# Start-up phase: PE warm-up transposes, an earlier first token-tile transpose, and an early Sqrt table load on ScalarE

A Trainium2 kernel in raw Bass, reviewed for correctness before it was run.

## The reference

~~~python
import math
import jax, jax.numpy as jnp
from jax import lax
import numpy as np
D_MODEL = 2048
BATCH = 1
SEQ = 128
DEPTH = 1
DEC_BATCH = 1
DEC_SEQ = 512
PAST_LEN = 128
GRID_W = 64
D_RNN = 1024
RNN_BLOCKS = 8
RNN_BS = D_RNN // RNN_BLOCKS
CONV_W = 4
CONV_LEFT = 2
LRU_C = 8.0
N_HEADS = 8
HD = 64
VD = 2 * HD
QK_W = N_HEADS * 2 * HD
ATT_W = N_HEADS * VD
Q_BLOCK = 128
ROPE_BASE = 10000.0
ROPE_AXIS_DIM = HD // 2
N_EXPERTS = 16
D_EXPERT = 1024
EC_FACTOR = 2
EPS = 1e-6
IN_COLS = 2 * D_RNN + 2 * QK_W + ATT_W + 2 * D_MODEL
SPLITS = (D_RNN, 2 * D_RNN, 2 * D_RNN + QK_W, 2 * D_RNN + 2 * QK_W, 2 * D_RNN + 2 * QK_W + ATT_W)
kernel_name = 'hybrid_diffusion_rglru_diffattn_ec'
def rmsnorm(x, g):
    xf = x.astype(jnp.float32)
    r = xf * lax.rsqrt(jnp.mean(xf * xf, axis=-1, keepdims=True) + EPS)
    return (r * g.astype(jnp.float32)).astype(x.dtype)
def modulation(cvec, w_mod, b_mod):
    m = jax.nn.silu(cvec) @ w_mod + b_mod
    return m[..., None, :]
def centred_conv(x, w, b):
    n = x.shape[1]
    xp = jnp.pad(x, ((0, 0), (CONV_LEFT, CONV_W - 1 - CONV_LEFT), (0, 0)))
    out = xp[:, 0:n] * w[0]
    for tap in range(1, CONV_W):
        out = out + xp[:, tap:tap + n] * w[tap]
    return out + b
def block_diag(x, w, b):
    B, n, C = x.shape
    xb = x.reshape(B, n, RNN_BLOCKS, RNN_BS)
    y = jnp.einsum('bnki,kij->bnkj', xb, w.astype(x.dtype))
    return y.reshape(B, n, C) + b.astype(x.dtype)
def _lin_comb(left, right):
    a1, b1 = left
    a2, b2 = right
    return a1 * a2, a2 * b1 + b2
def rglru_bidir(xc, wr, br, wi, bi, lam, h0):
    xf = xc.astype(jnp.float32)
    ys = []
    finals = []
    for d, rev in ((0, False), (1, True)):
        r = jax.nn.sigmoid(block_diag(xf, wr[d], br[d]))
        i = jax.nn.sigmoid(block_diag(xf, wi[d], bi[d]))
        log_a = -LRU_C * r * jax.nn.softplus(-lam[d].astype(jnp.float32))
        a = jnp.exp(log_a)
        bterm = jnp.sqrt(-jnp.expm1(2.0 * log_a)) * (i * xf)
        ca, cb = lax.associative_scan(_lin_comb, (a, bterm), reverse=rev, axis=1)
        h = ca * h0[:, d, None, :].astype(jnp.float32) + cb
        ys.append(h)
        finals.append(h[:, 0] if rev else h[:, -1])
    y = ys[0] + ys[1]
    return y.astype(xc.dtype), jnp.stack(finals, axis=1)
def axial_rope(n):
    rows = n // GRID_W
    row = jnp.repeat(jnp.arange(rows), GRID_W).astype(jnp.float32)
    col = jnp.tile(jnp.arange(GRID_W), rows).astype(jnp.float32)
    inv = ROPE_BASE ** (-jnp.arange(0, ROPE_AXIS_DIM, 2, dtype=jnp.float32) / ROPE_AXIS_DIM)
    ang = jnp.concatenate([row[:, None] * inv, col[:, None] * inv], axis=-1)
    return jnp.cos(ang), jnp.sin(ang)
def apply_rope(x, cos, sin):
    cos = cos[None, :, None, None, :].astype(x.dtype)
    sin = sin[None, :, None, None, :].astype(x.dtype)
    x1 = x[..., :HD // 2]
    x2 = x[..., HD // 2:]
    return jnp.concatenate([x1 * cos - x2 * sin, x2 * cos + x1 * sin], axis=-1)
def diff_attn(q, k, v, lam):
    s = jnp.einsum('bqhcd,bkhcd->bhcqk', q, k).astype(jnp.float32) * (HD ** -0.5)
    p = jax.nn.softmax(s, axis=-1)
    pd = p[:, :, 0] - lam * p[:, :, 1]
    return jnp.einsum('bhqk,bkhd->bqhd', pd.astype(v.dtype), v)
def blocked_diff_attn(q, k, v, lam):
    B, n = q.shape[0], q.shape[1]
    nb = n // Q_BLOCK
    qb = q.reshape(B, nb, Q_BLOCK, N_HEADS, 2, HD).swapaxes(0, 1)
    ob = lax.map(lambda qi: diff_attn(qi, k, v, lam), qb)
    return ob.swapaxes(0, 1).reshape(B, n, N_HEADS, VD)
def token_mixer(h, lp, layer_idx, h0, ctx_k, ctx_v, rope):
    B, n, _ = h.shape
    proj = h @ lp['w_in']
    xr, gr, q, k, v, gates = jnp.split(proj, SPLITS, axis=-1)
    xc = centred_conv(xr, lp['conv_w'], lp['conv_b'])
    y, h_fin = rglru_bidir(xc, lp['lru_wr'], lp['lru_br'], lp['lru_wi'], lp['lru_bi'], lp['lru_lam'], h0)
    out_a = (y * jax.nn.gelu(gr)) @ lp['w_a_out']
    q = q.reshape(B, n, N_HEADS, 2, HD)
    k = k.reshape(B, n, N_HEADS, 2, HD)
    v = v.reshape(B, n, N_HEADS, VD)
    lam_init = 0.8 - 0.6 * math.exp(-0.3 * layer_idx)
    lam = (jnp.exp(jnp.sum(lp['lam_q1'].astype(jnp.float32) * lp['lam_k1'].astype(jnp.float32)))
           - jnp.exp(jnp.sum(lp['lam_q2'].astype(jnp.float32) * lp['lam_k2'].astype(jnp.float32)))
           + lam_init)
    if ctx_k is None:
        o = diff_attn(q, k, v, lam)
    else:
        q = apply_rope(q, *rope)
        k = apply_rope(k, *rope)
        k_all = jnp.concatenate([ctx_k.astype(k.dtype), k], axis=1)
        v_all = jnp.concatenate([ctx_v.astype(v.dtype), v], axis=1)
        o = blocked_diff_attn(q, k_all, v_all, lam)
    o = rmsnorm(o, lp['g_sub']) * (1.0 - lam_init)
    out_b = o.reshape(B, n, ATT_W) @ lp['w_b_out']
    ga, gb = jnp.split(jax.nn.sigmoid(gates), 2, axis=-1)
    out = (ga * out_a + gb * out_b) @ lp['w_o']
    return out, k.reshape(B, n, N_HEADS, 2 * HD), v, h_fin
def expert_choice_ffn(h, w_router, w_gate, w_up, w_down):
    B, n, D = h.shape
    cap = EC_FACTOR * n // N_EXPERTS
    aff = jax.nn.softmax((h @ w_router).astype(jnp.float32), axis=-1)
    vals, idx = lax.top_k(aff.swapaxes(1, 2), cap)
    xs = jax.vmap(lambda hb, ib: hb[ib])(h, idx)
    hid = jax.nn.silu(jnp.einsum('becd,edf->becf', xs, w_gate)) * jnp.einsum('becd,edf->becf', xs, w_up)
    ye = jnp.einsum('becf,efd->becd', hid, w_down) * vals[..., None].astype(h.dtype)
    return jax.vmap(lambda ib, yb: jnp.zeros((n, D), yb.dtype).at[ib.reshape(-1)].add(yb.reshape(-1, D)))(idx, ye)
def trunk_layer(x, mod, lp, layer_idx, h0, ctx_k, ctx_v, rope):
    sh1, sc1, g1, sh2, sc2, g2 = jnp.split(mod, 6, axis=-1)
    h = rmsnorm(x, lp['g_pre1']) * (1 + sc1) + sh1
    t, k, v, h_fin = token_mixer(h, lp, layer_idx, h0, ctx_k, ctx_v, rope)
    x = x + g1 * rmsnorm(t, lp['g_post1'])
    h = rmsnorm(x, lp['g_pre2']) * (1 + sc2) + sh2
    f = expert_choice_ffn(h, lp['w_router'], lp['w_e_gate'], lp['w_e_up'], lp['w_e_down'])
    x = x + g2 * rmsnorm(f, lp['g_post2'])
    return x, k, v, h_fin
def setup_inputs(seed: int = 0) -> dict:
    key = jax.random.key(seed)
    ks = jax.random.split(key, 40)
    f32 = jnp.float32
    def nrm(i, shape, scale):
        return jax.random.normal(ks[i], shape, f32) * scale
    u = jax.random.uniform(ks[39], (DEPTH, 2, D_RNN), f32, 0.9, 0.999)
    return {
        'x_prompt': nrm(0, (BATCH, SEQ, D_MODEL), 1.0),
        'x_sample': nrm(1, (DEC_BATCH, DEC_SEQ, D_MODEL), 1.0),
        'cache_k': nrm(2, (DEC_BATCH, DEPTH, PAST_LEN, N_HEADS, 2 * HD), 1.0),
        'cache_v': nrm(3, (DEC_BATCH, DEPTH, PAST_LEN, N_HEADS, VD), 1.0),
        'state_rnn': nrm(4, (DEC_BATCH, DEPTH, 2, D_RNN), 0.5),
        'c': nrm(5, (DEC_BATCH, D_MODEL), 1.0),
        'c_ctx': nrm(6, (D_MODEL,), 1.0),
        'w_mod': nrm(7, (DEPTH, D_MODEL, 6 * D_MODEL), 0.5 * D_MODEL ** -0.5),
        'b_mod': nrm(8, (DEPTH, 6 * D_MODEL), 0.01),
        'g_pre1': 1.0 + nrm(9, (DEPTH, D_MODEL), 0.05),
        'g_post1': 1.0 + nrm(10, (DEPTH, D_MODEL), 0.05),
        'g_pre2': 1.0 + nrm(11, (DEPTH, D_MODEL), 0.05),
        'g_post2': 1.0 + nrm(12, (DEPTH, D_MODEL), 0.05),
        'w_in': nrm(13, (DEPTH, D_MODEL, IN_COLS), D_MODEL ** -0.5),
        'conv_w': nrm(14, (DEPTH, CONV_W, D_RNN), 0.5),
        'conv_b': nrm(15, (DEPTH, D_RNN), 0.01),
        'lru_wr': nrm(16, (DEPTH, 2, RNN_BLOCKS, RNN_BS, RNN_BS), RNN_BS ** -0.5),
        'lru_br': nrm(17, (DEPTH, 2, D_RNN), 0.01),
        'lru_wi': nrm(18, (DEPTH, 2, RNN_BLOCKS, RNN_BS, RNN_BS), RNN_BS ** -0.5),
        'lru_bi': nrm(19, (DEPTH, 2, D_RNN), 0.01),
        'lru_lam': jnp.log(u) - jnp.log1p(-u),
        'lam_q1': nrm(20, (DEPTH, HD), 0.1),
        'lam_k1': nrm(21, (DEPTH, HD), 0.1),
        'lam_q2': nrm(22, (DEPTH, HD), 0.1),
        'lam_k2': nrm(23, (DEPTH, HD), 0.1),
        'g_sub': 1.0 + nrm(24, (DEPTH, VD), 0.05),
        'w_a_out': nrm(25, (DEPTH, D_RNN, D_MODEL), D_RNN ** -0.5),
        'w_b_out': nrm(26, (DEPTH, ATT_W, D_MODEL), ATT_W ** -0.5),
        'w_o': nrm(27, (DEPTH, D_MODEL, D_MODEL), D_MODEL ** -0.5),
        'w_router': nrm(28, (DEPTH, D_MODEL, N_EXPERTS), D_MODEL ** -0.5),
        'w_e_gate': nrm(29, (DEPTH, N_EXPERTS, D_MODEL, D_EXPERT), D_MODEL ** -0.5),
        'w_e_up': nrm(30, (DEPTH, N_EXPERTS, D_MODEL, D_EXPERT), D_MODEL ** -0.5),
        'w_e_down': nrm(31, (DEPTH, N_EXPERTS, D_EXPERT, D_MODEL), D_EXPERT ** -0.5),
    }
def reference(x_prompt, x_sample, cache_k, cache_v, state_rnn, c, c_ctx, w_mod, b_mod,
              g_pre1, g_post1, g_pre2, g_post2, w_in, conv_w, conv_b, lru_wr, lru_br,
              lru_wi, lru_bi, lru_lam, lam_q1, lam_k1, lam_q2, lam_k2, g_sub, w_a_out,
              w_b_out, w_o, w_router, w_e_gate, w_e_up, w_e_down):
    n_lat = x_sample.shape[1]
    rope = axial_rope(n_lat)
    B_ctx = x_prompt.shape[0]
    B_dec = x_sample.shape[0]
    L_past = cache_k.shape[2]
    xp = x_prompt
    xs = x_sample
    ks_out, vs_out, st_out = [], [], []
    for l in range(DEPTH):
        lp = {
            'g_pre1': g_pre1[l], 'g_post1': g_post1[l], 'g_pre2': g_pre2[l], 'g_post2': g_post2[l],
            'w_in': w_in[l], 'conv_w': conv_w[l], 'conv_b': conv_b[l],
            'lru_wr': lru_wr[l], 'lru_br': lru_br[l], 'lru_wi': lru_wi[l], 'lru_bi': lru_bi[l],
            'lru_lam': lru_lam[l], 'lam_q1': lam_q1[l], 'lam_k1': lam_k1[l],
            'lam_q2': lam_q2[l], 'lam_k2': lam_k2[l], 'g_sub': g_sub[l],
            'w_a_out': w_a_out[l], 'w_b_out': w_b_out[l], 'w_o': w_o[l],
            'w_router': w_router[l], 'w_e_gate': w_e_gate[l], 'w_e_up': w_e_up[l], 'w_e_down': w_e_down[l],
        }
        mod_ctx = modulation(c_ctx[None, :], w_mod[l], b_mod[l])
        h0_ctx = jnp.zeros((B_ctx, 2, D_RNN), jnp.float32)
        xp, k_c, v_c, h_c = trunk_layer(xp, mod_ctx, lp, l, h0_ctx, None, None, None)
        ks_out.append(k_c)
        vs_out.append(v_c)
        st_out.append(h_c.astype(state_rnn.dtype))
        mod_lat = modulation(c, w_mod[l], b_mod[l])
        ctx_k = cache_k[:, l].reshape(B_dec, L_past, N_HEADS, 2, HD)
        ctx_v = cache_v[:, l]
        xs, _, _, _ = trunk_layer(xs, mod_lat, lp, l, state_rnn[:, l], ctx_k, ctx_v, rope)
    new_cache_k = jnp.stack(ks_out, axis=1)
    new_cache_v = jnp.stack(vs_out, axis=1)
    new_state_rnn = jnp.stack(st_out, axis=1)
    return (xp, xs, new_cache_k, new_cache_v, new_state_rnn)
_drawn_inputs = setup_inputs
def setup_inputs(seed=0):
    import zlib
    import numpy as np
    out = dict(_drawn_inputs(seed))
    spreads = {}
    factors = {'g_post2': 4.088,
     'lru_br': 27.709,
     'lru_bi': 6.016,
     'lam_q1': 57.784,
     'lam_k1': 25.704,
     'lam_q2': 5.114,
     'lam_k2': 64.0,
     'g_sub': 3.523}
    for name, (base, spread) in spreads.items():
        noise = np.random.default_rng([zlib.crc32(name.encode()), seed]).standard_normal(out[name].shape)
        drawn = base * np.exp(spread * noise) if base else spread * noise
        out[name] = __import__('jax').numpy.asarray(drawn.astype(out[name].dtype))
    for name, factor in factors.items():
        out[name] = (out[name] * factor).astype(out[name].dtype)
    return out
~~~

## The kernel before

This version passed the check below.

Parts that the change does not touch are left out, as marked.

~~~python
from contextlib import ExitStack
import numpy as np
import concourse.bass as bass
from concourse import mybir
F32 = mybir.dt.float32
F32R = mybir.dt.float32r
U32 = mybir.dt.uint32
ALU = mybir.AluOpType
ACT = mybir.ActivationFunctionType
AX = mybir.AxisListType
P = 128
D = 2048
N_LAT, N_CTX = 512, 128
N_TOK = N_LAT + N_CTX
TT = N_TOK // P
HALF = N_TOK // 2
KT = D // P
D_RNN = 1024
NB = D_RNN // P
NH, HD = 8, 64
PAST = 128
NKEY = PAST + N_LAT
NE = 16
D_EXP = 1024
CAP_LAT, CAP_CTX = 2 * N_LAT // NE, 2 * N_CTX // NE
CAP = CAP_LAT + CAP_CTX
EPS = 1e-6
ATT_SCALE = HD ** -0.5
LAM_INIT = 0.2
GRID_W = 64
V_COL, GATE_COL = 4096, 5120
NRAW = 4
NHL = 2
INC = 32
NEH = 3
NSLOT = 8
UNITS = 24
QUADS = [8, 2, 8, 8, 4, 8, NE * 6]
Q_MOD, Q_V, Q_IN, Q_GATE, Q_AB, Q_O, Q_EXP = (sum(QUADS[:i]) for i in range(7))
CW, CB, BR, BI, LAM_, H0, NEG = 0, 4, 5, 7, 9, 11, 13
NPRM = 15
N_PAR = 13
PER_HEAD = 48
NMOD = 3
MOD_TILES = (3, 3, 3, 3, 2, 2, 0, 0)
MOD_FROM = [sum(MOD_TILES[:n]) for n in range(8)]
START = [("mod", m) for m in range(8)] + [("v", 0)] + [x for h in range(1, 4) for x in [
    ("mod", 8 * h + m) for m in range(4)] + [("v", h)] + [("mod", 8 * h + m) for m in range(4, 8)]]
MOD_AT = {m: i for i, (what, m) in enumerate(START) if what == "mod"}
V_AT = {m: i for i, (what, m) in enumerate(START) if what == "v"}
assert all(i % NRAW == m for m, i in V_AT.items()) and len(START) == (Q_V + 1) * NRAW
ORDER = (4, 2, 3, 0, 1)
XS_GROUPS = (slice(0, 6), slice(6, 12), slice(12, 16))
def rope_tables():
    pos = np.arange(N_LAT)
    row, col = (pos // GRID_W).astype(np.float32), (pos % GRID_W).astype(np.float32)
    axis = HD // 2
    inv = (np.float32(10000.0) ** (-np.arange(0, axis, 2, dtype=np.float32) / np.float32(axis))).astype(np.float32)
    ang = np.concatenate([row[:, None] * inv, col[:, None] * inv], axis=-1).astype(np.float32)
    f = np.arange(P) % (HD // 2)
    sign = np.where(np.arange(P) % HD < HD // 2, -1.0, 1.0).astype(np.float32)
    return np.stack([np.cos(ang).T[f], np.sin(ang).T[f] * sign[:, None]], axis=1).astype(np.float32)
class Own:
    def __init__(self, eng, sem):
        self.eng, self.sem, self.n, self.off = eng, sem, 0, 0
    def done(self, ins):
        ins.then_inc(self.sem, 1)
        self.n += 1
    def settle(self):
        self.eng.wait_ge(self.sem, self.n + self.off)
    def enter(self, it, per):
        self.start, self.per, self.off = self.n, per, it * per
    def leave(self, count):
        assert self.n - self.start == self.per, (self.n - self.start, self.per)
        self.n, self.off = self.start + count * self.per, 0
def trunk(nc, a, out_ctx, out_lat, out_k, out_v, out_state):
    ctx = ExitStack()
    with ctx:
        base = -(-nc.sbuf_base // 64) * 64
        top = {"at": base}
        def at(name, shape, dt, offset):
            size = int(np.prod(shape[1:])) * 4
            assert offset % 32 == 0 and offset + size <= nc.sbuf_usable_end, (name, offset, size)
            return nc.alloc_sbuf_tensor_at(name, shape, dt, offset=offset)
        def area(size):
            o = top["at"]
            top["at"] += -(-size // 64) * 64
            return o
        def sem(name):
            return ctx.enter_context(nc.semaphore(name))
        def dram(name, shape):
            return nc.dram_tensor(name, shape, F32).ap()
        UB = D * 4
        raw_at = area(NRAW * UB)
        raw = at("raw", [P, NRAW, D], F32, raw_at)
        split_at = area(NHL * UB)
        w_hi = at("w_hi", [P, NHL, D], F32R, split_at)
        w_lo = at("w_lo", [P, NHL, D], F32R, area(NHL * UB))
        ra, rb = area(KT * N_TOK * 4), area(KT * N_TOK * 4)
        hi = at("hi", [P, KT, N_TOK], F32R, ra)
        lo = at("lo", [P, KT, N_TOK], F32R, rb)
        ident = at("ident", [P, P], F32, area(P * 4))
        mean_mat = at("mean_mat", [P, P], F32, area(P * 4))
        prm_at = area(NB * NPRM * 4)
        prm_all = at("prm_all", [P, NB, NPRM], F32, prm_at)
        misc = at("misc", [P, 32], F32, area(128))
        stats = at("stats", [P, 64], F32, area(256))
        state_col = at("state_col", [P, 2 * NB], F32, area(64))
        eps_col, lam_col, gsub_col, ones_col = (misc[:, i:i + 1] for i in range(4))
        s0 = top["at"]
        s_end = nc.sbuf_usable_end
        PLACED = {}
        def place(at0, items):
            o, made = at0, {}
            for name, shape, dt in items:
                made[name] = at(name, shape, dt, o)
                PLACED[name] = o
                o += -(-int(np.prod(shape[1:])) * 4 // 64) * 64
            assert o <= s_end, (o, s_end)
            return made
        zT = at("zT", [P, KT, N_TOK], F32, rb)
        x_in = at("x_in", [P, TT, D], F32, ra)
        xT = at("xT", [P, KT, N_TOK], F32, rb)
        A = place(s0, [("m_rows", [P, 2, 512], F32), ("spare", [P, 3 * 1024], F32), ("junk0", [P, D], F32),
# ... lines 125 to 145 left out
        C = place(s0, [("rope", [P, 2, N_LAT], F32), ("k_turn", [P, N_LAT], F32), ("q_turn", [P, N_LAT], F32),
# ... lines 147 to 182 left out
        L = place(reg1, [(n, [P, N_TOK], F32) for n in
                         ("lr0", "la0", "ld0", "lr1", "la1", "li0", "li1", "ld1")])
        mix = at("mix", [P, KT, N_TOK], F32, s0)
        lg = misc[:, 8:24]
        G = place(s0 + KT * N_TOK * 4, [("gate", [P, 2, 2, N_TOK], F32), ("mix_b", [P, N_TOK], F32)])
        assert PLACED["mix_b"] + N_TOK * 4 <= PLACED["pT"] + 1344
        t_out = at("t_out", [P, TT, D], F32, s0)
        late = s0 + TT * UB + 6016
        VL = at("vec_rows2", [P, 2, D], F32, late)
        NA, NB_ = 3 * P, 2 * P
# ... lines 193 to 211 left out
        T = place(s0 + TT * D * 4, [("aff", [P, 16], F32), ("affT", [NE, N_TOK], F32), ("vals", [NE, CAP], F32),
# ... lines 213 to 228 left out
        E = place(eb, [("xs", [P, D], F32), ("ye", [P, D], F32), ("hid", [P, D_EXP], F32)])
# ... lines 230 to 247 left out
        ps = ctx.enter_context(nc.psum_tensor("ps", [P, 8, 512], F32))
# ... lines 249 to 263 left out
        S = {n: sem(n) for n in (
# ... lines 265 to 288 left out
        LATER = {"state_turned": ("rows_turned", 2), "state_row": ("cols_ready", 1), "state_stored": ("c_loaded", 48),
# ... lines 290 to 301 left out
        CREDIT = {"mod_used": KT, "m_row_ready": 1, "bank_taken": TT, "v_free": 1, "in_taken": 2, "stage_free": 2,
# ... lines 303 to 333 left out
        F_UNIT = KT + 2
        LAST = NE - 1
        TAIL = (0, 1, 2, TT - 1, 3)
# ... lines 337 to 706 left out
            head(NH - 1, True)
            pool.wait_ge(S["y_stored"], NH * 16)
            pool.wait_ge(S["pdT_done"], NH * TT)
            pool.wait_ge(S["av_done"], NH)
            pool.sem_inc(phase, 1)
            with pool.Fori(0, 4) as i:
                for j in range(4):
                    wait(pool, "mix_done", i * 4 + j - 1)
                    plain()
                    for s in range(2):
                        pool.dma_start(G["gate"][:, j % 2, s, :], d_proj[bass.ds((i * 4 + 40 + s * KT + j) * P, P), :]
                                       ).then_inc(S[f"g_loaded{j % 2}"], 16)
            change(pool, 4, False)
            def x_tile(q):
                t = ORDER[q]
                src = a["x_sample"][0][t * P:(t + 1) * P, :] if t < TT - 1 else a["x_prompt"][0]
                pool.dma_start(x_t[:, q % 2, :], src).then_inc(S[f"xt_loaded{q % 2}"], 16)
            def bcast(x):
                return x.to_broadcast([P, D])
            pool.wait_ge(halves_used, used((Q_O + 4) * 4))
            x_tile(0)
            pool.dma_start(shift[:], bcast(d_mod[1:2, 3 * D:4 * D])).then_inc(S["vec_ctx_loaded"], 16)
            pool.wait_ge(S["o_taken"], 12)
            pool.dma_start(VL[:, 1, :], bcast(d_vec[1:2, :])).then_inc(S["vec_ctx_loaded"], 16)
            x_tile(1)
            def store_h2(q):
                t = ORDER[q]
                pool.dma_start(d_h2[t * P:(t + 1) * P, :], h2[:, q % 2, :]).then_inc(S[f"h2_stored{q % 2}"], 16)
            for q in range(3):
                pool.wait_ge(S["x2_ready"], q + 1)
                if q + 2 < TT:
                    x_tile(q + 2)
                pool.wait_ge(S["h2_ready"], q + 1)
                if q == 0:
                    pool.dma_start(VL[:, 1, :], bcast(d_vec[0:1, :])).then_inc(S["shift_loaded"], 16)
                    pool.dma_start(shift[:], bcast(d_mod[0:1, 3 * D:4 * D])).then_inc(S["shift_loaded"], 16)
                store_h2(q)
            pool.wait_ge(S["h2_ready"], 4)
            store_h2(3)
            pool.wait_ge(S["affT_taken"], 4)
            pool.tensor_tensor(even_odd(h2[:, 0, :]), even_odd(h2[:, 0, :]), by_parity(shift[:]), ALU.add
                               ).then_inc(S["h2_ready"], 1)
            pool.wait_ge(S["h2_ready"], 5)
            store_h2(4)
            pool.wait_ge(S["h2_stored0"], 3 * 16)
            pool.wait_ge(S["h2_stored1"], 2 * 16)
            def gather(e):
                pool.wait_ge(S["idx_ready"], e + 1)
                plain()
                pool.indirect_dma_start(E["xs"][0:CAP, :], None, d_h2,
                                        bass.IndirectOffsetOnAxis(T["idx_e"][0:CAP, 0:1], 0)
                                        ).then_inc(S["gathered"], 16)
            def scatter(e):
                wait(pool, "ye_ready", 2 * e + 2)
                plain()
                pool.indirect_dma_start(d_f, bass.IndirectOffsetOnAxis(T["sidx"][0:CAP, 0:1], 0), E["ye"][0:CAP, :],
                                        None, compute_op=ALU.add).then_inc(S["scattered"], 16)
                stored("scattered", (e + 1) * 16, "ye_free")
            for x in (xs_hi, xs_lo, hid_hi, hid_lo):
                pool.memset(x[:, :, CAP:].bitcast(F32), 0.0).then_inc(S["pad_set"], 1)
            gather(0)
            with pool.Fori(0, NE - 1) as e:
                gather(e + 1)
                scatter(e)
            wait(pool, "ye_ready", 2 * LAST + 2)
            plain()
            pool.indirect_dma_start(d_f, bass.IndirectOffsetOnAxis(T["sidx"][0:CAP_CTX, 0:1], 0), E["ye"][0:CAP_CTX, :],
                                    None, compute_op=ALU.add).then_inc(S["scattered"], 16)
        @block.scalar
        def _(act):
            give(act, "in_taken", "gate_taken")
            own = Own(act, act_own)
            r1 = A["rows1"]
            for dst, src in ((r1[0:16, :], a["c"][0]), (r1[16:32, :], a["c_ctx"])):
                act.dma_start(dst, src.rearrange("(r p) -> r p", p=P)).then_inc(S["c_loaded"], 16)
            act.dma_start(ident[:], a["ident"]).then_inc(S["c_loaded"], 16)
            act.wait_ge(S["const_set"], 1)
            act.activation(misc[:, 4:5], eps_col, ACT.Silu)
            act.wait_ge(S["cols_ready"], 1)
            act.activation(A["sc"][:], A["cols1"][:], ACT.Silu).then_inc(S["c_act"], 1)
            act.sem_inc(hi_ready, 2 * Q_V * NRAW)
            def load_x(t):
                src = a["x_sample"][0][t * P:(t + 1) * P, :] if t < TT - 1 else a["x_prompt"][0]
                act.dma_start(x_in[:, t, :], src).then_inc(x_loaded[t % 2], 16)
            def square(t):
                act.wait_ge(x_loaded[t % 2], (t // 2 + 1) * 16)
                own.settle()
                own.done(act.activation(A["junk0"][:], x_in[:, t, :], ACT.Square, accum_out=stats[:, t:t + 1]))
                own.settle()
                act.activation(stats[:, 8 + t:9 + t], stats[:, t:t + 1], ACT.Sqrt, bias=eps_col, scale=1.0 / D
                               ).then_inc(S["sqrt_x"], 1)
            def take_x(t):
                for kq in (0, 2):
                    act.wait_ge(S["x_turned"], 4 * t + kq + 1)
                    act.activation(xT[:, 4 * kq:4 * kq + 4, t * P:(t + 1) * P],
                                   ps[:, 4 + kq, :].rearrange("p (k n) -> p k n", k=4), ACT.Copy
                                   ).then_inc(S["xt_act"], 1)
            def tokens(k):
                for v, s in ((0, slice(0, N_LAT)), (1, slice(N_LAT, N_TOK))):
                    own.done(act.activation(xT[:, k, s], xT[:, k, s], ACT.Identity, scale=A["A1"][:, v, k:k + 1],
                                            bias=A["cols3"][:, 32 * v + k:32 * v + k + 1]))
                own.settle()
                act.activation(hi[:, k, :], xT[:, k, :], ACT.Copy).then_inc(S["tok_hi"], 1)
            def row_out(s):
                act.wait_ge(S["start_used"], 4 * s + 4)
                if s >= 2:
                    act.wait_ge(S["rows3_turned"], s - 1)
                act.activation(A["m_rows"][:, s % 2, :], ps[:, start_bank(s), :], ACT.Copy).then_inc(S["row_act"], 1)
            load_x(0)
            load_x(1)
            for t in range(TT):
                square(t)
                if t + 2 < TT:
                    load_x(t + 2)
                if t:
                    take_x(t - 1)
            row_out(0)
            row_out(1)
            take_x(TT - 1)
            act.wait_ge(S["xt_act"], 2 * TT)
            act.sem_inc(phase, 1)
            for h in range(4):
                if h:
                    row_out(2 * h)
                v_split_hi(act, h, True)
                if h:
                    row_out(2 * h + 1)
                act.wait_ge(S["a1_ready"], h + 1)
                for k in range(4 * h, 4 * h + 4):
                    tokens(k)
            split_hi(act, Q_V, 4)
            act.wait_ge(S["small_dve"], 1)
            act.activation(A["lams"][0:1, 2:4], A["lams"][0:1, 0:2], ACT.Exp).then_inc(S["small_act"], 1)
            act.wait_ge(S["small_dve"], 2)
            act.activation(A["sp_b"][:], A["sp_a"][:], ACT.Exp, scale=-1.0).then_inc(S["small_act"], 1)
            for kq in range(4):
                split_hi(act, Q_V + 1, kq + 1)
            def gates_hi(n):
                wait(act, "xc_ready", n + 1)
                act.activation(xc_hi[:], C["xc"][:], ACT.Copy).then_inc(S["row_act"], 1)
                act.wait_ge(S["lruw_loaded"], n * 32 + 32)
                act.activation(lw_hi[:], C["lru_w"][:], ACT.Copy).then_inc(S["row_act"], 1)
            for u in range(32):
                split_hi(act, Q_IN + u // 4, u % 4 + 1)
                if u == 31:
                    gates_hi(0)
                act.wait_ge(S["in_a_done"], u + 1)
                wait(act, "stage_free", u - 1)
                act.activation(stage[:, u % 2, 0:HALF], ps[:, 5, 0:HALF], ACT.Copy).then_inc(S["in_taken"], 1)
                act.wait_ge(halves_used, used(u + Q_IN * 4 + 1))
                act.activation(stage[:, u % 2, HALF:N_TOK], ps[:, 6, 0:HALF], ACT.Copy).then_inc(S["in_taken"], 1)
                if u % 8 == 6:
                    wait(act, "mod_used", (u // 8 + 1) * KT)
                    act.activation(acc_hi[:], mod_acc[:], ACT.Copy).then_inc(S["mod_hi"], 1)
            act.sem_inc(phase, 1)
            att = C["att"]
            def branch(k):
                brings = {0: (S["z_loaded0"], 16), 3: (S["z_loaded1"], 32), 6: (S["z_loaded1"], 48), NB: (S["z_loaded0"], 32)}
                if k == 0:
                    act.wait_ge(halves_used, used(Q_AB * 4))
                if k in brings:
# ... lines 868 to 875 left out
            def head(h, final):
# ... lines 877 to 896 left out
                def lru_root(d):
                    act.wait_ge(S["lru_q"], h * 2 + d + 1)
                    act.activation(L[f"lr{d}"][:], L[f"ld{d}"][:], ACT.Sqrt).then_inc(S["lru_sqrt"], 1)
                def exps(qt):
                    act.wait_ge(S["score_max"], h * TT + qt + 1)
# ... lines 902 to 972 left out
                else:
                    ab_second_hi(0)
                    act.activation(misc[:, 4:5], eps_col, ACT.Sqrt)
                act.wait_ge(S["ms_done"], h + 1)
                for b, s in ((2, slice(0, N_LAT)), (3, slice(N_LAT, N_TOK))):
                    last = act.activation(rsd[:, s], ps[:, b, 0:s.stop - s.start], ACT.Sqrt, bias=eps_col)
                last.then_inc(S["ms_sqrt"], 1)
            with act.Fori(0, NH - 1) as h:
# ... lines 981 to 1017 left out
            def first_root(ps_):
                wait(act, "rs1_sum", ps_ + 1)
                sl = (slice(42, 45), slice(40, 42))[ps_]
                act.activation(stats[:, sl], stats[:, sl], ACT.Sqrt, bias=eps_col, scale=1.0 / D
                               ).then_inc(S["rs1_sqrt"], 1)
            def square(q):
# ... lines 1024 to 1028 left out
                own.settle()
                act.activation(stats[:, 48 + t:49 + t], stats[:, 48 + t:49 + t], ACT.Sqrt, bias=eps_col, scale=1.0 / D
                               ).then_inc(S["x2_sqrt"], 1)
            def take_x2(q, banks, first=0):
# ... lines 1033 to 1055 left out
            for c in range(4):
# ... lines 1057 to 1078 left out
                if c == 3:
                    act.activation(misc[:, 4:5], eps_col, ACT.Sqrt)
                squares(1, c)
            first_root(1)
# ... lines 1083 to 1087 left out
            act.activation(logit_rows[:], ps[:, 6, 0:2 * P], ACT.Copy).then_inc(S["x2T_taken"], 1)
            act.activation(misc[:, 5:6], eps_col, ACT.Exp)
            act.wait_ge(S["logit_max"], 4)
            for i in range(2):
                act.activation(aff2[:, i, :], lg2[:, i, :], ACT.Exp, bias=T["sm"][:, 2 + i:3 + i],
                               accum_out=T["sm"][:, 4 + i:5 + i]).then_inc(S["logit_exp"], 1)
            act.activation(misc[:, 4:5], eps_col, ACT.Silu)
            for k in range(NEH):
                exp_split_hi(act, 0, k)
# ... lines 1097 to 1140 left out
            expert(NE - 1, 1, True)
            act.activation(misc[:, 4:5], eps_col, ACT.Sqrt)
            for i, t in enumerate(TAIL):
                if t < TT - 1:
# ... lines 1145 to 1153 left out
                else:
# ... lines 1155 to 1157 left out
                    wait(act, "f_half", 3)
                act.activation(stats[:, 8 + t:9 + t], stats[:, t:t + 1], ACT.Sqrt, bias=eps_col, scale=1.0 / D
                               ).then_inc(S["f_sqrt"], 1)
        @block.vector
        def _(dve):
# ... lines 1163 to 1165 left out
            TS, TTn, STT = dve.tensor_scalar, dve.tensor_tensor, dve.scalar_tensor_tensor
            dve.memset(eps_col, EPS)
            dve.memset(mean_mat[:], 1.0 / P)
            dve.memset(A["ones_row"][:], 1.0).then_inc(S["const_set"], 1)
# ... lines 1170 to 1176 left out
            own.done(dve.memset(c2[:], 0.0))
            dve.tensor_reduce(sel2[:], ident[:].rearrange("p (q r) -> p r q", q=4)[:, 0:2, :], AX.X, ALU.add)
            own.settle()
            dve.wait_ge(S["c_act"], 1)
            dve.tensor_copy(c2[:, :, 0:2], A["sc"][:].rearrange("p (v k) -> p k v", v=2)).then_inc(S["c_ready"], 1)
            def norm_diagonal(t):
                dve.wait_ge(S["sqrt_x"], t + 1)
                own.done(dve.reciprocal(stats[:, 16 + t:17 + t], stats[:, 8 + t:9 + t]))
                own.settle()
                TS(A["diag"][:, t % 2, :], ident[:], stats[:, 16 + t:17 + t], None, ALU.mult).then_inc(S["xn_ready"], 1)
            def take_x(t):
                for kq in (1, 3):
# ... lines 1189 to 1549 left out
            def router_weights():
# ... lines 1551 to 1556 left out
                for v in range(2):
                    last = dve.tensor_reduce(bias_sum[:, v, :], bias_in[:, v, :, :].rearrange("p k e -> p e k"), AX.X, ALU.add)
                    own.done(last) if v == 0 else last.then_inc(S["bias_in"], 1)
                own.done(dve.tensor_reduce(sel16[:], ident[:].rearrange("p (q r) -> p r q", q=4)[:, 0:NE, :], AX.X, ALU.add))
                own.done(TTn(T["swr"][:], T["wr"][:], by_channel(rcols[:, 0:16]), ALU.mult))
                own.settle()
# ... lines 1563 to 1825 left out
                expert(2 * i, 0, False)
                expert(2 * i + 1, 1, False)
            expert(NE - 2, 0, False)
            expert(NE - 1, 1, True)
            dve.wait_ge(S["g2_loaded"], 32)
            def gain(i, t):
                if i == 0:
                    for p in range(2):
                        wait(dve, "f_half", p + 1)
                        if p:
                            TTn(stats[:, 0:1], stats[:, 0:1], stats[:, 5:6], ALU.add).then_inc(S["f_half"], 1)
                        last = TTn(gained[:, t, half_of(p)].rearrange("p (b n) -> p b n", b=2), ps[:, 2 * p:2 * p + 2, :],
                                   G2[:, 0, half_of(p)].rearrange("p (b n) -> p b n", b=2), ALU.mult)
                elif t < TT - 1:
                    wait(dve, "f_sqrt", i + 1)
                    last = TTn(blocks(gained[:, t, :]), ps[:, 4 * (t % 2):4 * (t % 2) + 4, :], blocks(G2[:, 0, :]), ALU.mult)
                else:
                    dve.wait_ge(*f_loaded(t))
                    last = TTn(gained[:, t, :], f_slot(t), G2[:, 1, :], ALU.mult)
                last.then_inc(S["f_gained"], 1)
                wait(dve, "f_gained", i + 1)
            def result(i, t):
                wait(dve, "f_sqrt", i + 1)
                own.done(dve.reciprocal(stats[:, 16 + t:17 + t], stats[:, 8 + t:9 + t]))
                own.settle()
                for p in range(2 if i == TT - 1 else 1):
                    s = half_of(p) if i == TT - 1 else slice(0, D)
                    STT(gained[:, t, s], gained[:, t, s], stats[:, 16 + t:17 + t], t_out[:, t, s], ALU.mult, ALU.add
                        ).then_inc(S["y_done"], 1)
            for i, t in enumerate(TAIL):
                gain(i, t)
                result(i, t)
        @block.tensor
        def _(pe):
            pe.sem_inc(halves_used, 2 * NHL + 2 * Q_V * NRAW)
            def turn(out, in_, n=P):
                return pe.transpose(out, in_, ident[0:n, 0:n])
            pe.wait_ge(S["c_loaded"], 48)
            turn(ps[:, 7, 0:32], A["rows1"][:], 32).then_inc(S["rows_turned"], 1)
            def turn_x(t):
                pe.wait_ge(S["xn_ready"], t + 1)
                for kq in range(4):
                    if t:
                        pe.wait_ge(S[("xt_act", "xt_dve")[kq % 2]], 2 * (t - 1) + kq // 2 + 1)
                    for k in range(4 * kq, 4 * kq + 4):
                        last = pe.matmul(ps[:, 4 + kq, (k % 4) * P:(k % 4 + 1) * P], x_in[:, t, k * P:(k + 1) * P],
                                         A["diag"][:, t % 2, :], start=True, stop=True)
                    last.then_inc(S["x_turned"], 1)
            def mod_unit(m):
                i, bank, kp = MOD_AT[m], start_bank(m // 4), m % 4
                start_loaded(pe, i)
                if kp == 0 and m >= 16:
                    pe.wait_ge(S["row_act"], m // 4 - 1)
                for kk in range(4):
                    last = pe.matmul(ps[32 * kk:32 * kk + 32, bank, :], c2[:, 4 * kp + kk, :],
                                     raw[:, i % NRAW, kk * 512:kk * 512 + 512], start=(kp == 0), stop=(kp == 3))
                last.then_inc(S["start_used"], 1)
            def turn_rows(s):
                bank, at0 = turn_at(s)
                pe.wait_ge(S["row_act"], s + 1)
                if s % 2:
                    pe.wait_ge(S["cols_taken"], s // 2 + 1)
                elif s > 2:
                    pe.wait_ge(S["a1_ready"], s // 2)
                for n in range(4):
                    last = pe.matmul(ps[:, bank, at0 + 2 * n:at0 + 2 * n + 2], A["m_rows"][:, s % 2, n * P:(n + 1) * P],
                                     sel2[:], start=True, stop=True)
                last.then_inc(S["rows3_turned"], 1)
            def turn_parameters():
                pe.wait_ge(par_loaded, N_PAR * 16)
                turn(ps[:, 4, 0:48], A["rows3"][:], 48)
                turn(ps[:, 5, 0:105], A["rows2"][:], 105).then_inc(S["rows_turned"], 1)
            def spread_lambda():
                pe.wait_ge(S["lam_val"], 1)
                pe.matmul(ps[:, 7, 0:1], A["ones_row"][:], A["lams"][0:1, 5:6], start=True, stop=True
                          ).then_inc(S["lam_spread"], 1)
            pe.wait_ge(S["c_ready"], 1)
            mod_unit(0)
            mod_unit(1)
            turn_parameters()
            for m in range(2, 8):
                mod_unit(m)
                if m == 7:
                    turn_rows(0)
                if m >= 3:
                    turn_x(m - 3)
            turn_rows(1)
            pe.sem_inc(phase, 1)
            pe.wait_ge(S["xt_act"], 2 * TT)
            pe.wait_ge(S["xt_dve"], 2 * TT)
            def wide(quad, c, first_bank_free, out_sem, tok_wait):
                for kq in range(4):
                    unit_wait(pe, quad, kq)
                    for kk in range(4):
                        k = 4 * kq + kk
                        tok_wait(k)
                        s = slice(kk * 512, (kk + 1) * 512)
                        for t in range(TT):
                            if k == 0:
                                first_bank_free(t)
                            ts = slice(t * P, (t + 1) * P)
                            last = three(pe, ps[:, t, :], hi[:, k, ts], lo[:, k, ts], w_hi[:, kq % 2, s],
                                         w_lo[:, kq % 2, s], k == 0, k == KT - 1)
                            if k == KT - 1 and t < TT - 1:
                                last.then_inc(out_sem, 1)
                    last.then_inc(halves_used, 2)
            def first_values(k, amid=None):
                kq, s = k // 4, slice(k % 4 * 512, k % 4 * 512 + 512)
                if k % 4 == 0:
                    unit_wait(pe, Q_V, kq)
                pe.wait_ge(S["tok_lo"], k + 1)
                for t in range(TT):
                    ts = slice(t * P, (t + 1) * P)
                    last = three(pe, ps[:, t, :], hi[:, k, ts], lo[:, k, ts], w_hi[:, kq % 2, s], w_lo[:, kq % 2, s],
                                 k == 0, k == KT - 1)
                    if k == KT - 1 and t < TT - 1:
                        last.then_inc(S["bank_done"], 1)
                    if amid is not None and t == 1:
                        turn_rows(amid)
                if k % 4 == 3:
                    last.then_inc(halves_used, 2)
            def mod_units(a, b):
                for m in range(a, b):
                    mod_unit(m)
            mod_units(8, 9)
            first_values(0)
            mod_units(9, 11)
            first_values(1)
            mod_units(11, 13)
            first_values(2)
            turn_rows(2)
            mod_units(13, 16)
            first_values(3, amid=3)
            mod_units(16, 18)
            first_values(4)
            mod_units(18, 20)
            first_values(5)
            mod_units(20, 21)
            first_values(6)
            turn_rows(4)
            mod_units(21, 24)
            first_values(7, amid=5)
            mod_units(24, 26)
            first_values(8)
            mod_units(26, 28)
            first_values(9)
            mod_units(28, 30)
            first_values(10)
            turn_rows(6)
            mod_units(30, 32)
            first_values(11, amid=7)
            for k in range(12, KT):
                first_values(k)
            spread_lambda()
            wide(Q_V + 1, 1, lambda t: wait(pe, "bank_taken", t + 1), S["bank_done"], lambda k: None)
            def unit_piece(j, half, ks, bank):
                ms = slice(half * HALF, (half + 1) * HALF)
                for k in ks:
                    s = slice(k * P, (k + 1) * P)
                    wh, wl = w_hi[:, j % 2, s], w_lo[:, j % 2, s]
                    out = ps[:, bank, 0:HALF]
                    pe.matmul(out, wl, hi[:, k, ms], start=(k % 16 == 0), stop=False)
                    pe.matmul(out, wh, lo[:, k, ms], start=False, stop=False)
                    last = pe.matmul(out, wh, hi[:, k, ms], start=False, stop=(k == KT - 1))
                return last
# ... lines 1991 to 2016 left out
            def head(h, steps):
                def keys():
                    pe.wait_ge(S["kp_loaded"], h * 16 + 16)
                    pe.wait_ge(S["k_loaded"], h * 80 + 16)
                    wait(pe, "pdT_taken", h * TT)
                    turn(ps[:, 4, 0:P], C["k_past"][:])
                    turn(ps[:, 7, 0:P], C["k"][:, N_LAT:]).then_inc(S["kt_done"], 1)
                def lru(d):
                    if d == 0:
# ... lines 2026 to 2050 left out
                def turn_probs(qt):
# ... lines 2052 to 2057 left out
                    for kt in range(5 if qt < TT - 1 else 1):
                        out = ps[:, 4, kt * P:(kt + 1) * P] if kt < 4 else ps[:, 7, 0:P]
                        last = turn(out, p[:, kt * P:(kt + 1) * P])
                    last.then_inc(S["pdT_done"], 1)
                def values():
# ... lines 2063 to 2161 left out
            def turn_x2_group(q, g, bank):
# ... lines 2163 to 2176 left out
                for k in range(4 * g, 4 * g + 4):
                    last = turn(ps[:, bank, (k % 4) * P:(k % 4 + 1) * P], t_out[:, ORDER[q], k * P:(k + 1) * P])
                last.then_inc(S["x2T_done"], 1)
            def turn_x2(q, banks):
# ... lines 2181 to 2195 left out
            def turn_affinities(q):
                pe.wait_ge(S["aff_ready"], q + 1)
                if q:
                    pe.wait_ge(S["affT_taken"], q)
                turn(ps[0:NE, 7, 0:P], T["aff"][:]).then_inc(S["affT_done"], 1)
            def router_pair():
                for g in range(4):
# ... lines 2203 to 2215 left out
            def turn_last_affinities():
                pe.wait_ge(S["aff_ready"], 4)
                for i in range(2):
                    last = turn(ps[0:NE, 0, i * P:(i + 1) * P], aff2[:, i, :])
                last.then_inc(S["affT_done"], 1)
            for c in range(4):
                for kq in range(4):
                    o_unit(0, c, kq)
                    if c == 0 and kq == 3:
                        wait(pe, "mix_done", KT)
                        pe.wait_ge(S["wr_loaded"], 5 * 16)
                        turn(ps[:, 0, 0:64], rrows[:], 64).then_inc(S["rrows_turned"], 1)
                    if c == 2 and kq == 1:
                        wait(pe, "bias_in", 1)
# ... lines 2230 to 2250 left out
            pe.wait_ge(S["top_ready"], 1)
            turn(ps[0:CAP, 6, 0:NE], T["vals"][:], NE)
            turn(ps[0:CAP, 7, 0:NE], T["idx_f"][:], NE).then_inc(S["topT_done"], 1)
            def turn_xs(b, blocks, done):
                for k in blocks:
                    n = k % 6 if k < 12 else k - 12
                    at_ = k % 2 * (D // 2) + k // 2 * P
                    last = turn(ps[:, b + 1 + k // 6, n * CAP:(n + 1) * CAP], E["xs"][0:CAP, at_:at_ + P], CAP)
                if done:
                    last.then_inc(S["xsT_done"], 1)
# ... lines 2261 to 2268 left out
            def expert(e, par, last_one):
# ... lines 2270 to 2282 left out
                for h in range(2):
                    pe.wait_ge(S["hid_done"], 2 * e + h + 1)
                    for k in range(4):
                        last = turn(ps[:, (a_, b_)[h], k * CAP:(k + 1) * CAP],
                                    E["hid"][0:CAP, (4 * h + k) * P:(4 * h + k + 1) * P], CAP)
                    last.then_inc(S["hidT_done"], 1)
                    if h == 0 and last_one:
                        wait(pe, "ye_ready", 2 * e)
                        turn(ps[0:16, b_ + 3, 0:P], state_col[:]).then_inc(S["state_turned"], 1)
                    if h == 0 and not last_one:
                        turn_xs(b_, range(4, 6), True)
# ... lines 2294 to 2311 left out
            for t in range(TT - 1):
# ... lines 2313 to 2321 left out
                for c in range(4):
                    pe.matmul(ps[:, b + c, :], ident[:], f_slot(t)[:, c * 512:(c + 1) * 512], start=True, stop=False)
                for c in range(4):
                    if t == 0:
# ... lines 2326 to 2329 left out
_INS = ["x_prompt", "x_sample", "cache_k", "cache_v", "state_rnn", "c", "c_ctx", "w_mod", "b_mod", "g_pre1", "g_post1",
# ... lines 2331 to 2333 left out
_OUTS = [(1, N_CTX, D), (1, N_LAT, D), (1, 1, N_CTX, NH, 2 * HD), (1, 1, N_CTX, NH, 2 * HD), (1, 1, 2, D_RNN)]
def kernel(**inputs):
# ... lines 2336 to 2339 left out
    given["rope"] = rope_tables()
    given["ident"] = np.eye(P, dtype=np.float32)
    arrays, aps = {}, {}
    for n, x in given.items():
        arrays[f"in_{n}"] = x
        aps[n] = nc.dram_tensor(f"in_{n}", x.shape, mybir.dt.from_np(x.dtype), kind="ExternalInput").ap()
    outs = [nc.dram_tensor(f"out_{i}", s, F32, kind="ExternalOutput").ap() for i, s in enumerate(_OUTS)]
# ... lines 2347 to 2350 left out
~~~

## The change

The change shortens the start of the kernel. The tensor engine runs `WARM` = 32 identity transposes into PSUM bank 6 as a warm-up. `turn_x(0)` moves ahead of modulation units 2 to 7, so the first normalised token tile is turned as soon as its diagonal is ready. ScalarE issues a dummy `Sqrt` right after the conditioning `Silu`, so the table switch overlaps the loading of `x` and does not delay the first row norm.

~~~diff
--- before.py
+++ after.py
@@ -40,8 +40,9 @@
 CW, CB, BR, BI, LAM_, H0, NEG = 0, 4, 5, 7, 9, 11, 13
 NPRM = 15
 N_PAR = 13
 PER_HEAD = 48
+WARM = 32
 NMOD = 3
 MOD_TILES = (3, 3, 3, 3, 2, 2, 0, 0)
 MOD_FROM = [sum(MOD_TILES[:n]) for n in range(8)]
 START = [("mod", m) for m in range(8)] + [("v", 0)] + [x for h in range(1, 4) for x in [
@@ -783,8 +784,9 @@
             act.wait_ge(S["const_set"], 1)
             act.activation(misc[:, 4:5], eps_col, ACT.Silu)
             act.wait_ge(S["cols_ready"], 1)
             act.activation(A["sc"][:], A["cols1"][:], ACT.Silu).then_inc(S["c_act"], 1)
+            act.activation(misc[:, 4:5], eps_col, ACT.Sqrt)
             act.sem_inc(hi_ready, 2 * Q_V * NRAW)
             def load_x(t):
                 src = a["x_sample"][0][t * P:(t + 1) * P, :] if t < TT - 1 else a["x_prompt"][0]
                 act.dma_start(x_in[:, t, :], src).then_inc(x_loaded[t % 2], 16)
@@ -1902,13 +1904,16 @@
             pe.wait_ge(S["c_ready"], 1)
             mod_unit(0)
             mod_unit(1)
             turn_parameters()
+            for n in range(WARM):
+                turn(ps[:, 6, n % 4 * P:(n % 4 + 1) * P], ident[:])
+            turn_x(0)
             for m in range(2, 8):
                 mod_unit(m)
                 if m == 7:
                     turn_rows(0)
-                if m >= 3:
+                if m >= 4:
                     turn_x(m - 3)
             turn_rows(1)
             pe.sem_inc(phase, 1)
             pe.wait_ge(S["xt_act"], 2 * TT)
~~~

## The check

The check is the build for the chip, then a run in the instruction-level simulator with its race detector on. The run must end, and the outputs must be finite and agree with the reference within bounds. The ways it can end:

A. it passes
B. a data race: two accesses to the same memory (SBUF, PSUM or DRAM) that nothing orders, a PSUM bank conflict among them
C. a semaphore race: a wait that different increments can meet, or an increment or clear that is not ordered with a wait and can change what the wait sees
D. deadlock or hang: instructions wait on each other for ever, whether the build finds the cycle, the simulator stops, or the run times out
E. NaN or inf turns up in an output or on the way
F. wrong values: finite, but they differ from the reference by more than the check allows
G. a read of memory that was never written or still holds another tile's data, or an access out of bounds
H. the build refuses the kernel: no space, an operand or instruction that the hardware rules do not allow, or a check of the builder such as low-precision accumulation
I. the chip stops the program with an error

## The review, before the run

**Trip count of `turn_x`.** Before, `m >= 3` gave tiles 0 to 4. Now there is one explicit `turn_x(0)`, and `m >= 4` gives tiles 1 to 4. `x_turned` still receives 4 increments per tile in the same order. The `xt_act`/`xt_dve` waits for t ≥ 1 are unchanged.

**Deadlock.** `turn_x(0)` waits for `xn_ready` ≥ 1. That needs DVE's `norm_diagonal(0)`, which needs `sqrt_x` from ACT's `square(0)`, which needs only the x DMA. None of the ACT steps up to there waits for mod units 2 to 7, because `row_out(0)` comes after `square(4)`. DVE's parameter copy can wait only for `rows_turned`, which PE raises in `turn_parameters()`, still ahead of the moved call. No cycle is visible.

**PSUM banks 4 and 5.** `turn_parameters` writes them, DVE reads them, and `turn_x(0)` overwrites them with no wait of its own beyond `xn_ready`. The two mod units that used to stand between waited only for weight loads. The ordering therefore already came from `xn_ready`, and the version before passed.

**PSUM bank 6.** The first PE writes visible there are the warm transposes. `turn_x(0)` then writes it with `start=True` on the same in-order engine. Nobody reads the warm output. `ident` is covered by `pe.wait_ge(S["c_loaded"], 48)`.

**Open modulation group.** After `mod_unit(1)` the kp group in `start_bank(0)` is still open. `turn_x(0..3)` wrote banks 4 to 7 before `row_out(0)` read that bank, so it must lie in 0 to 3. The new writes cannot clear its bits.

**PE overwriting PE.** Each 128-column slice of bank 6 is written eight times with no semaphore. Accumulation groups already depend on PE writes landing in issue order; the Trainium skill's PSUM page says the same.

**Numerics and reads.** `eps_col` is set before `const_set`, and Sqrt of 1e-6 is finite. The dummy result is never used. No semaphore count changes.

**ACT scratch column `misc[:, 4:5]`: least trusted.** ACT's sequence is now:

1. `act.activation(misc[:, 4:5], eps_col, ACT.Silu)`, with no increment.
2. `act.wait_ge(S["cols_ready"], 1)`.
3. The `A["sc"]` activation, which raises `c_act`.
4. `act.activation(misc[:, 4:5], eps_col, ACT.Sqrt)`.

Steps 1 and 4 write the same bytes. `cols_ready` comes from DVE after PE turned `rows1`. That chain starts at DMA loads and does not include completion of step 1. `c_act` is raised after step 1, but ACT waits for nothing derived from it before step 4. There is no `own.done`/`own.settle` pair either. Only issue order on one engine separates the two writes.

The rest of the kernel treats that as insufficient outside PE. DVE marks `own.done(dve.memset(c2[:], 0.0))` and settles before `tensor_copy` writes part of `c2`, which is a pure write after write. The later dummy `Exp` goes to `misc[:, 5:6]`, not column 4. The `logit_max` wait after it does not cover it, so sharing a column would leave it unordered with the next `Silu` into `misc[:, 4:5]`. The other visible pairs of writes to column 4 are far apart, with handshakes through other engines between them. The new pair is the first with none.

If the detector asks for a completion edge between same-engine writes, it reports this pair early in the run. If it accepts ACT's FIFO order for write after write, nothing else visible fails. A spare `misc` column, or an `own.done` on the first dummy with a settle before the second, would close it.

Chances: A 0.35, B 0.55, C 0.02, D 0.03, E 0.01, F 0.01, G 0.01, H 0.01, I 0.01.

Forecast: B

## The result

The version failed with a data race.

~~~text
RaceCondition: Single-core race (core 0)
WRITE(misc_57) without proper synchronization with prior op WRITE(misc_57) which is Activation instruction #4, but this WRITE is only synchronized with Activation instructions through #0.
Prior Instruction I-1900 : ACT Activation wait:S[const_set]>=1 out=[dt.float32@misc_57_set+4:[[32, 128], [1, 1]]] in=[dt.float32@misc_57_set:[[32, 128], [1, 1]], 0, 1, 0] func=ActivationFunctionType.Silu 
Current Instruction I-1903 : ACT Activation out=[dt.float32@misc_57_set+4:[[32, 128], [1, 1]]] in=[dt.float32@misc_57_set:[[32, 128], [1, 1]], 0, 1, 0] func=ActivationFunctionType.Sqrt 
~~~

## The repair

A later version passed the same check. Against the failing version:

~~~diff
--- before.py
+++ after.py
@@ -779,19 +779,19 @@
             own = Own(act, act_own)
             r1 = A["rows1"]
             for dst, src in ((r1[0:16, :], a["c"][0]), (r1[16:32, :], a["c_ctx"])):
                 act.dma_start(dst, src.rearrange("(r p) -> r p", p=P)).then_inc(S["c_loaded"], 16)
             act.dma_start(ident[:], a["ident"]).then_inc(S["c_loaded"], 16)
             act.wait_ge(S["const_set"], 1)
             act.activation(misc[:, 4:5], eps_col, ACT.Silu)
             act.wait_ge(S["cols_ready"], 1)
             act.activation(A["sc"][:], A["cols1"][:], ACT.Silu).then_inc(S["c_act"], 1)
-            act.activation(misc[:, 4:5], eps_col, ACT.Sqrt)
+            act.activation(misc[:, 5:6], eps_col, ACT.Sqrt)
             act.sem_inc(hi_ready, 2 * Q_V * NRAW)
             def load_x(t):
                 src = a["x_sample"][0][t * P:(t + 1) * P, :] if t < TT - 1 else a["x_prompt"][0]
                 act.dma_start(x_in[:, t, :], src).then_inc(x_loaded[t % 2], 16)
             def square(t):
                 act.wait_ge(x_loaded[t % 2], (t // 2 + 1) * 16)
                 own.settle()
                 own.done(act.activation(A["junk0"][:], x_in[:, t, :], ACT.Square, accum_out=stats[:, t:t + 1]))
                 own.settle()
~~~

## Why

**The fault.** ScalarE writes one scratch column twice, with nothing between that shows the first write has completed:

- `act.activation(misc[:, 4:5], eps_col, ACT.Silu)`, which was there before.
- `act.activation(misc[:, 4:5], eps_col, ACT.Sqrt)`, which the change added.

Both are dummy activations that bring in a table set early. The value is not used in any line shown. Both still write the same 4 bytes in each of 128 partitions. The tool prints the same output operand for I-1900 (`Silu`) and I-1903 (`Sqrt`): `out=[dt.float32@misc_57_set+4:[[32, 128], [1, 1]]]`.

**How the message comes about.** ScalarE issues the `Silu` after `const_set`. It then waits for `cols_ready`, runs the activation into `A["sc"]` that raises `c_act`, and issues the `Sqrt`.

- The first `Silu` has no `then_inc`, so its own completion raises nothing.
- `cols_ready` belongs to the chain that turns `rows1`. PE starts that chain on `pe.wait_ge(S["c_loaded"], 48)`, which counts three DMA completions. No ScalarE activation has to finish for it.
- `c_act` rises on a ScalarE activation that follows the `Silu`. DVE waits for it, but ScalarE waits for nothing that comes from it before the `Sqrt`.

So at the `Sqrt` ScalarE has observed the completion of none of its own activations. The tool says this as "only synchronized with Activation instructions through #0", against a prior write that is "#4". Issue order on the ScalarE queue does not count for this pair.

In the version before, the next write to column 4 in the visible ScalarE code came much later. Between the two lay `own.done`/`own.settle` pairs in `square` and `tokens` and many waits on other engines. That version passed.

**The repair.** One line changes: the new dummy writes `misc[:, 5:6]`. The start-up `Silu` and `Sqrt` no longer share a byte, so there is nothing left to order between them. This removes the conflict itself and does not merely hide it from the check. The other visible writer of column 5 is `act.activation(misc[:, 5:6], eps_col, ACT.Exp)` in the router phase, after many settles and handshakes. The repaired version passed with both.

**What has nothing to do with it.** The repair leaves `WARM`, the 32 warm-up transposes into bank 6, the early `turn_x(0)` and the bound `m >= 4` as they were. The passing run clears them, including the repeated PE writes to the same bank 6 slices, which no semaphore separates.

**Other repairs, not run.** Giving the first dummy an `own.done` and settling before the second, or making ScalarE wait for `c_act` ≥ 1 before the `Sqrt`, should also supply the missing completion. Both add a wait to the ScalarE queue that the repair does not need.

**Not settled.** The message does not say how instructions are numbered, so "#4" is not tied here to a count of lines. No run shows whether the early table load saves time.

## On a chip

No harm is likely: both writes go to a scratch column whose value no visible line reads, so whichever lands last changes no output. The Trainium skill's PSUM page calls the ScalarE queue strict FIFO, and its VectorE page measures stale results for same-engine reads after writes, ScalarE's accumulator output among them. Two same-engine writes are not covered by a measurement there, so the verdict rests on the visible code.

## The review in hindsight

The review was right in both letter and place. The deciding step was to list the four ScalarE instructions and ask of each wait where its increment comes from: "`c_act` is raised after step 1, but ACT waits for nothing derived from it before step 4." The tool states the same thing as "through #0".

It also found evidence in the kernel's own habits: the settled `c2` memset before a second write to the same tile, and the later dummy `Exp` placed in column 5. Its suggested cure, a spare `misc` column, is the repair that passed.

It cleared the warm-up transposes, the moved `turn_x(0)` and the trip counts, and the passing version confirms all three. The chance it left for A rested on whether the detector accepts queue order on ScalarE for two writes, which no line shown could decide.

## What to carry to other kernels

A dummy instruction issued for a side effect, such as loading an activation table, still writes its destination. When one is added, look for the previous write to those bytes, on the same engine too (outside PE), and name the wait or the explicit drain that proves it complete.
For each wait in between, check that its chain of increments includes the completion of the earlier write, or of a later compute instruction on the same in-order engine (the first `Silu` raises nothing, and the version before passed on later ScalarE completions), not just work issued near it.
If the value is never used, a separate scratch column removes the conflict between the two without a stall; the other writers of that column need the same check.
Here the race detector objected to two unordered ScalarE writes, yet the passing version kept repeated PE writes to one PSUM slice, so clearance for one engine does not carry over to another.
